# One decoder layer step: gated attention, convolution, SGU and MLP branches

A Trainium2 kernel in Tile, and a series of changes to it. Each change is traced through the code, then its result is given.

The kernel runs one decoder layer over 320 tokens, 256 prompt and 64 sample, held as 128-row tiles. Weights stream in halves of 256 rows by 512 columns: a sync-queue DMA fills `wraw`, ScalarE rounds it into `whi`, VectorE puts the residue in `wlo`, and TensorE adds three products per block into PSUM tiles of tag `main`. Attention, convolution set-up, normalisation and cache work are queued per half in `side` by `spread` and `later`, and `fill` pops them in list order between matmul blocks; `pace` emits the convolution taps. `after` and `run_delayed` hold back parts of such a step by a number of fills, so that a chain over several engines is emitted in stages. Reads and writes of each tile order the engines, and tiles of one tag share slots, so a new tile's first write waits for the old tile's last access.

## The inputs

The reference program's inputs, by name, type and shape:

~~~text
x_prompt: float32 [1, 256, 2048]
x_sample: float32 [8, 8, 2048]
mem_prompt: float32 [1, 256, 2048]
cache_mem_k: float32 [1, 8, 256, 4, 256]
cache_mem_v: float32 [1, 8, 256, 4, 256]
state_conv: float32 [1, 8, 30, 1024]
attn_norm_g: float32 [1, 2048]
w_in: float32 [1, 2048, 11264]
b_gate: float32 [1, 6144]
sgu_ln_g: float32 [1, 1024]
sgu_ln_b: float32 [1, 1024]
sgu_w: float32 [1, 8, 128, 128]
sgu_b: float32 [1, 8, 128]
w_a_out: float32 [1, 1024, 2048]
conv_w: float32 [1, 31, 1024]
conv_b: float32 [1, 1024]
conv_ln_g: float32 [1, 1024]
conv_ln_b: float32 [1, 1024]
w_b_out: float32 [1, 1024, 2048]
mem_norm_g: float32 [1, 2048]
w_mem_kv: float32 [1, 2048, 2048]
w_c_out: float32 [1, 1024, 2048]
w_o: float32 [1, 2048, 2048]
mlp_norm_g: float32 [1, 2048]
w_up: float32 [1, 2048, 8192]
w_down: float32 [1, 8192, 2048]
final_norm_g: float32 [2048]
~~~

## The kernel

This version passes the check below. Parts that the changes do not touch are left out, as marked.

~~~python
from collections import defaultdict
from contextlib import ExitStack
import concourse.bass as bass
import concourse.tile as tile
from concourse import mybir
from concourse.masks import make_identity
from concourse._compat import with_exitstack
F32 = mybir.dt.float32
F32R = mybir.dt.float32r
AF = mybir.ActivationFunctionType
ALU = mybir.AluOpType
AX = mybir.AxisListType
D = 2048
NP, NS, NT = 256, 64, 320
DEPTH_LOAD = 4
RAW_BUFS = 3
DEPTH_SPLIT = 2
EPS = 1e-6
CONV_PACE = 0.75
WARM = 5
class PacedVector:
    HALF = ("tensor_scalar", "tensor_copy")
    def __init__(self, engine):
        self.engine = engine
        self.spent = 0.0
    def __getattr__(self, name):
        fn = getattr(self.engine, name)
        def call(*args, **kw):
            out = kw["out"] if "out" in kw else args[0]
            n = out.size() // out.partition_size()
            self.spent += 0.08 + n * (0.0006 if name in self.HALF else 0.00105)
            return fn(*args, **kw)
        return call
@with_exitstack
def decoder_step_kernel(
    ctx: ExitStack,
    tc: tile.TileContext,
    x_prompt, x_sample, mem_prompt, cache_k, cache_v, state_conv,
    attn_g, w_in, b_gate, sgu_ln_g, sgu_ln_b, sgu_w, sgu_b, w_a_out,
    conv_w, conv_b, conv_ln_g, conv_ln_b, w_b_out, mem_g, w_kv,
    w_c_out, w_o, mlp_g, w_up, w_down, final_g,
    y_prompt, y_sample, out_k, out_v, out_hist_p, out_hist_s, out_chunk_v,
):
    nc = tc.nc
    V = PacedVector(nc.vector)
    pool = ctx.enter_context(tc.tile_pool(name="sb", bufs=1))
    psum = ctx.enter_context(tc.tile_pool(name="ps", bufs=1, space=bass.MemoryType.PSUM))
    counter = [0]
    def sb(shape, tag, dt=F32, bufs=1, name=None):
        counter[0] += 1
        return pool.tile(shape, dt, tag=tag, name=f"{name or tag}_{counter[0]}", bufs=bufs)
    def ps_main(shape):
        counter[0] += 1
        return psum.tile(shape, F32, tag="main", name=f"acc_{counter[0]}", bufs=6)
    def ps_misc(shape):
        counter[0] += 1
        return psum.tile(shape, F32, tag="misc", name=f"misc_{counter[0]}", bufs=2)
    def tmp():
        return sb([128, NT], "tr", bufs=3)
    def f32(ap):
        return ap.bitcast(F32)
    def split(hi, lo, src):
        nc.scalar.activation(hi, src, AF.Copy)
        V.tensor_tensor(out=lo, in0=src, in1=f32(hi), op=ALU.subtract)
    def split_scaled(hi, lo, src, g):
        nc.scalar.activation(hi, src, AF.Copy, scale=g)
        V.scalar_tensor_tensor(
            out=lo, in0=src, scalar=g, in1=f32(hi), op0=ALU.mult, op1=ALU.subtract
        )
    delayed = []
    clock = [0]
    def after(n, fn):
        delayed.append((clock[0] + n, fn))
    def run_delayed():
        clock[0] += 1
        due = [d for d in delayed if d[0] <= clock[0]]
        for d in due:
            delayed.remove(d)
            d[1]()
    def newton(r, v, t):
        V.tensor_tensor(out=t, in0=r, in1=r, op=ALU.mult)
        V.tensor_tensor(out=t, in0=t, in1=v, op=ALU.mult)
        V.tensor_scalar(t, t, -0.5, 1.5, op0=ALU.mult, op1=ALU.add)
        V.tensor_tensor(out=r, in0=r, in1=t, op=ALU.mult)
    def flush():
        while delayed:
            delayed.pop(0)[1]()
    def rstd_chain(v, r, t, sums, scale, then=None, gap=1, between=()):
        V.tensor_scalar(v, sums, scale, EPS, op0=ALU.mult, op1=ALU.add)
        def root():
            nc.scalar.activation(r, v, AF.Sqrt)
        def invert():
            V.reciprocal(r, r)
        def refine():
            newton(r, v, t())
            if then:
                then()
        for k, fn in enumerate((root, invert, refine)):
            if gap:
                after((k + 1) * gap, fn)
            else:
                fn()
                for other in between[k:k + 1]:
                    other()
    def rstd_row(v, sums, scale):
        r = sb([128, NT], "rstd")
        rstd_chain(v, r, tmp, sums, scale)
        return r
    def rstd_col(sums, scale, n=1, then=None, gap=1, between=()):
        c = sb([128, 3, 4], "rs", bufs=2)
        v, t, r = c[:, 0, :n], c[:, 1, :n], c[:, 2, :n]
        rstd_chain(v, r, lambda: t, sums, scale, then, gap, between)
        return r
    groups = []
    def add_group(src, k0, nk, n0, kind, key):
        groups.append(dict(src=src, k0=k0, nk=nk, n0=n0, kind=kind, key=key))
    win = w_in[0]
# ... lines 118 to 140 left out
    for f in range(4):
        for n in range(4):
            add_group(w_up[0], 0, 16, 2048 * f + 512 * n, "T", ("up", 4 * f + n))
        for n in range(4):
            add_group(w_down[0], 16 * f, 16, 512 * n, "T", ("down", 4 * f + n))
    halves = []
    first = {}
    for g in groups:
        first[g["key"]] = len(halves)
        for h in range(g["nk"] // 2):
            halves.append((g, h))
    NH = len(halves)
    ends = [h == g["nk"] // 2 - 1 and g["kind"] == "T" for g, h in halves]
    raws, parts = {}, {}
    issued = [0, 0, 0]
    def pieces(j):
        return (slice(0, 1), slice(1, 2)) if j == 0 else (slice(0, 2),)
    def load_to(i):
        while issued[0] <= min(i, NH - 1):
            j = issued[0]
            g, h = halves[j]
            t = sb([128, 2, 512], "wraw", bufs=RAW_BUFS, name="wraw")
            r0 = (g["k0"] + 2 * h) * 128
            src = g["src"][r0:r0 + 256, g["n0"]:g["n0"] + 512].rearrange("(k p) n -> p k n", p=128)
            for ks in pieces(j):
                nc.sync.dma_start(t[:, ks], src[:, ks])
            raws[j] = t
            issued[0] += 1
    def split_part(j, k):
        g, h = halves[j]
        hi, t = parts[j][:2]
        nc.scalar.activation(hi[:, k], t[:, k], AF.Copy, scale=col("attn_g", 2 * h + k))
    def residue_part(j, k):
        g, h = halves[j]
        hi, t, lo = parts[j]
        V.scalar_tensor_tensor(
            out=lo[:, k], in0=t[:, k], scalar=col("attn_g", 2 * h + k),
            in1=f32(hi[:, k]), op0=ALU.mult, op1=ALU.subtract,
        )
    def split_alloc(j):
        hi = sb([128, 2, 512], "whi", F32R, bufs=3, name="whi")
        parts[j] = [hi, raws.pop(j)]
    def residue_alloc(j):
        parts[j].append(sb([128, 2, 512], "wlo", F32R, bufs=3, name="wlo"))
    def split_to(i):
        while issued[1] <= min(i, NH - 1):
            j = issued[1]
            issued[1] += 1
            split_alloc(j)
            if halves[j][0]["src"] is win:
                for k in range(2):
                    split_part(j, k)
            else:
                nc.scalar.activation(parts[j][0], parts[j][1], AF.Copy)
    def residue_to(i):
        while issued[2] <= min(i, NH - 1):
            j = issued[2]
            issued[2] += 1
            residue_alloc(j)
            if halves[j][0]["src"] is win:
                for k in range(2):
                    residue_part(j, k)
            else:
                hi, t, lo = parts[j]
                V.tensor_tensor(out=lo, in0=t, in1=f32(hi), op=ALU.subtract)
    side = defaultdict(list)
    def spread(lo, hi, steps):
        slots = [i for i in range(lo, hi) if not ends[i]] or [lo]
        for s, fn in enumerate(steps):
            side[slots[s * len(slots) // len(steps)]].append(fn)
    def later(at, fn):
        side[at].append(fn)
    S = {}
    def prologue():
# ... lines 215 to 222 left out
        def x_load(c0, w):
            cs = slice(c0, c0 + w)
            nc.sync.dma_start(xn[:, :, cs], xp_v[:, :, cs])
            nc.sync.dma_start(xs[:, cs], xs_v[:, cs])
# ... lines 227 to 247 left out
        ):
            nc.gpsimd.dma_start(rest[r0:r0 + n, :], src[0].rearrange("(r c) -> r c", c=128))
            S["col"][name] = r0
            r0 += n
        vecs = sb([128, 120], "vecs")
        S["vecs"] = vecs
        vp = ps_misc([128, 512])
        nc.tensor.transpose(vp[:, :16], ag, ident[:16, :16])
        V.tensor_copy(vecs[:, 104:120], vp[:, :16])
        S["hh"] = sb([128, 16, NT], "HH", F32R, name="hh")
# ... lines 258 to 267 left out
        S["x_load"](1024, 512)
    def x_in_step(m):
        pt = ps_misc([128, 512])
        for a, p, c0 in S["toks"]:
            nc.tensor.transpose(
                pt[:, c0:c0 + p], a[:, 128 * m:128 * (m + 1)], S["ident"][:p, :p]
            )
        split(S["hh"][:, m], S["hl"][:, m], pt[:, :NT])
    def early_steps():
        ident = S["ident"]
        ss = {}
        def vec_step():
            vp = ps_misc([128, 512])
            nc.tensor.transpose(vp[:, :104], S["rest"], ident[:104, :104])
            nc.scalar.activation(S["vecs"][:, :104], vp[:, :104], AF.Copy)
            mask = sb([128, 4], "rowmask")
            V.tensor_reduce(
                mask, ident.rearrange("p (h b s) -> p b h s", h=4, b=4), axis=AX.XY, op=ALU.add
            )
            S["mask"] = mask
        def sq_step(c, i):
            a, p, c0 = S["toks"][i]
            d = sb([128, 512], "at", bufs=3)
            nc.scalar.activation(
                d[:p], a[:, 512 * c:512 * (c + 1)], AF.Square, accum_out=S["xss"][:p, i, c:c + 1]
            )
        def rstd_step():
            tot = sb([128, 3], "xst3")
            V.tensor_reduce(tot, S["xss"], axis=AX.X, op=ALU.add)
            ss["r"] = rstd_col(tot, 1.0 / D, 3, spread_step)
        def spread_step():
            for i, (a, p, c0) in enumerate(S["toks"]):
                b = ss[i] = sb([128, 128], "at", bufs=3)
                V.tensor_copy(b[:p], ss["r"][:p, i:i + 1].to_broadcast([p, 128]))
        def row_step():
            pr = ps_misc([128, 512])
            for i, (a, p, c0) in enumerate(S["toks"]):
                nc.tensor.matmul(pr[:, c0:c0 + p], ss[i][:p], ident[:p, :p], start=True, stop=True)
            S["rstd1"] = sb([128, NT], "rstd1")
            nc.scalar.activation(S["rstd1"], pr[:, :NT], AF.Copy)
        return (
            [lambda c=c, i=i: sq_step(c, i) for c in range(4) for i in range(3)],
            [rstd_step, row_step, vec_step],
        )
    def col(name, i):
        c = S["col"][name] + i
        return S["vecs"][:, c:c + 1]
    def conv_setup():
        ident = S["ident"]
        cx = [sb([128, 4, 590], "T3a", name="cx0"), sb([128, 4, 590], "T3b", name="cx1")]
        S["cx"] = cx
        S["dc"] = sb([128, 8, NT], "T6", name="dc")
        hist = sb([120, 2, 1024], "T4a", name="hist")
        cwn = sb([31, 1024], "T4b", name="cwn")
        for g in range(2):
            nc.sync.dma_start(
                hist[:, g], state_conv[0, 4 * g:4 * g + 4].rearrange("b t c -> (b t) c")
            )
        nc.sync.dma_start(cwn, conv_w[0])
        nc.sync.dma_start(out_hist_s[0, :, 0:14, :], state_conv[0, :, 8:22, :])
        for t in cx:
            nc.gpsimd.memset(t[:, :, 0:30], 0.0)
        cw = sb([128, 8, 31], "cw")
        S["cw"] = cw
        steps = []
        def cw_step():
            p = ps_misc([128, 8, 64])
            for ct in range(8):
                nc.tensor.transpose(
                    p[:, ct, :31], cwn[:, 128 * ct:128 * (ct + 1)], ident[:31, :31]
                )
            nc.scalar.activation(cw, p[:, :, :31], AF.Copy)
        steps.append(cw_step)
        def hist_step(ct):
            p = ps_misc([128, 2, 256])
            for g in range(2):
                nc.tensor.transpose(
                    p[:, g, :120], hist[:, g, 128 * ct:128 * (ct + 1)], ident[:120, :120]
                )
            dst = cx[ct // 4][:, ct % 4, 286:590].rearrange("p (b w) -> p b w", w=38)
            for g in range(2):
                nc.scalar.activation(
                    dst[:, 4 * g:4 * g + 4, 0:30],
                    p[:, g, :120].rearrange("p (b t) -> p b t", t=30), AF.Copy,
                )
        for ct in range(8):
            steps.append(lambda ct=ct: hist_step(ct))
        return steps
    def cx_of(ct):
        return S["cx"][ct // 4][:, ct % 4]
    def conv_step(ct, w):
# ... lines 359 to 361 left out
        os_ = S["dc"][:, ct, NP:NT].rearrange("p (b s) -> p b s", s=8)
        wc = S["cw"][:, ct, w:w + 1]
        for out, src in ((o, c[:, w:w + NP]), (os_, cs[:, :, w:w + 8])):
            if w == 0:
# ... lines 366 to 373 left out
        def prompt(g):
            p = ps_misc([128, 4, 128])
            for i in range(4):
                nc.tensor.transpose(p[:, i], cx_of(4 * g + i)[:, 158:286], ident)
            t = sb([128, 512], "at", bufs=3)
            nc.scalar.activation(t, p.rearrange("p a b -> p (a b)"), AF.Copy)
            nc.gpsimd.dma_start(out_hist_p[0, 0, :, 512 * g:512 * (g + 1)], t[98:128, :])
# ... lines 381 to 404 left out
        def sum_step(c0, c1):
            if c0 == 1:
                st["acc"] = sb([128, NT], "lnacc", name="lnacc")
                V.tensor_tensor(out=st["acc"], in0=dc[:, 0], in1=dc[:, 1], op=ALU.add)
                c0 = 2
            for c in range(c0, c1):
                V.tensor_tensor(out=st["acc"], in0=st["acc"], in1=dc[:, c], op=ALU.add)
        steps.append(lambda: sum_step(1, 4))
        steps.append(lambda: sum_step(4, 8))
        def mean_step():
            st["m"] = ps_misc([128, 512])
            nc.tensor.matmul(st["m"][:, :NT], S["ones"], st["acc"], start=True, stop=True)
            for c in range(4):
                V.tensor_tensor(out=dc[:, c], in0=dc[:, c], in1=st["m"][:, :NT], op=ALU.subtract)
        def mean2_step():
            for c in range(4, 8):
                V.tensor_tensor(out=dc[:, c], in0=dc[:, c], in1=st["m"][:, :NT], op=ALU.subtract)
        steps += [mean_step, mean2_step]
        def sq_step(c0, c1):
            for c in range(c0, c1):
                if c == 0:
                    nc.scalar.activation(st["acc"], dc[:, 0], AF.Square)
                else:
                    t = tmp()
                    nc.scalar.activation(t, dc[:, c], AF.Square)
                    V.tensor_tensor(out=st["acc"], in0=st["acc"], in1=t, op=ALU.add)
        for c in range(0, 8, 2):
            steps.append(lambda c=c: sq_step(c, c + 2))
        def var_step():
            v = ps_misc([128, 512])
            nc.tensor.matmul(v[:, :NT], S["ones"], st["acc"], start=True, stop=True)
            st["r"] = rstd_row(st["acc"], v[:, :NT], 1.0)
        steps.append(var_step)
        return steps, st
    def silu_step(c, st):
# ... lines 440 to 444 left out
        after(1, lambda: nc.scalar.activation(sg, z, AF.Sigmoid, bias=b, scale=g))
        def scale():
            V.tensor_scalar(z, z, g, b, op0=ALU.mult, op1=ALU.add)
            V.tensor_tensor(out=z, in0=z, in1=sg, op=ALU.mult)
        after(2, scale)
    def yb_step(c):
        if c == 0:
            S["yb"] = [sb([128, 8, NT], t, F32R, name="yb") for t in ("T4a", "T4b")]
        split(S["yb"][0][:, c], S["yb"][1][:, c], S["dc"][:, c])
# ... lines 454 to 467 left out
        def tr_step(g0):
            p = ps_misc([128, 4, 128])
            for i in range(4):
                nc.tensor.transpose(p[:, i], wn[:, g0 + i], ident)
            nc.scalar.activation(wT[:, g0:g0 + 4], p, AF.Copy)
# ... lines 473 to 484 left out
    def vnat_alloc():
        v01 = sb([128, 2, 1024], "T7", name="vnat01")
        v2b = sb([128, 2, 1024], "T4a", name="vnat2")
        S["vnat"] = (v01[:, 0], v01[:, 1], v2b[:, 0])
        S["sgub"] = v2b[:, 1].rearrange("p (g t) -> p g t", g=8)
        nc.gpsimd.dma_start(
            v2b[:, 1], sgu_b[0].rearrange("g t -> (g t)").partition_broadcast(128)
        )
    TOKW = (0, 128, 192)
    def v_tr_step(n, tt, tiles):
        p = ps_misc([128, 4, 128])
        for i in range(4):
            nc.tensor.transpose(p[:, i], tiles[i][:, TOKW[tt]:TOKW[tt] + 128], S["ident"])
        nc.scalar.activation(
            S["vnat"][tt][:, 512 * n:512 * (n + 1)], p.rearrange("p a b -> p (a b)"), AF.Copy
        )
    def v_ln_steps():
        vn = S["vnat"]
        st = {}
        def stats(tt):
            if tt == 0:
                st["mv"] = sb([128, 3, 2], "bnmv")
            bs = sb([128, 2, 6], "bnst", bufs=2)
            for i in range(2):
                V.bn_stats(bs[:, i], vn[tt][:, 512 * i:512 * (i + 1)])
            V.bn_aggr(st["mv"][:, tt], bs)
        def rstd():
            st["r"] = rstd_col(st["mv"][:, :, 1], 1.0, 3)
        def scale(tt, half):
            if tt == 0 and half == 0:
                flush()
# ... lines 516 to 558 left out
    def ya_step(g):
        if g == 0:
            flush()
            S["ya"] = sb([128, 2, 8, NT], "T2", F32R, name="ya")
        split(S["ya"][:, 0, g], S["ya"][:, 1, g], S["u"][:, g])
# ... lines 564 to 572 left out
    def mem_sq_step(i, t):
        for c in range(2):
            d = sb([128, 512], "at", bufs=3)
            src = S["mem"][i][:, t, 512 * c:512 * (c + 1)]
            acc = sb([128, 1], "ss", bufs=3)
            nc.scalar.activation(d, src, AF.Square, accum_out=acc)
            tot = S["mss"][:, 0, t:t + 1]
            if i == 0 and c == 0:
                V.tensor_copy(tot, acc)
            else:
                V.tensor_tensor(out=tot, in0=tot, in1=acc, op=ALU.add)
        if i == 1 and t == 1:
            S["mrstd"] = sb([128, 2], "mrstd")
# ... lines 586 to 588 left out
    def mem_tr_step(k):
        if k == 0:
            S["mh"] = sb([128, 16, 256], "T1", F32R, name="mh")
            S["ml"] = sb([128, 16, 256], "T2", F32R, name="ml")
        p = ps_misc([128, 2, 256])
        for t in range(2):
            nc.tensor.transpose(
                p[:, 0, 128 * t:128 * (t + 1)],
                S["mem"][k // 8][:, t, 128 * (k % 8):128 * (k % 8 + 1)], S["ident"],
            )
        split_scaled(S["mh"][:, k], S["ml"][:, k], p[:, 0], col("mem_g", k))
    def kT_step(n, t, kn):
        if n == 0 and t == 0:
            S["kT"] = sb([128, 8, 256], "T7", name="kT")
        p = ps_misc([128, 4, 128])
        for j in range(4):
            nc.tensor.transpose(p[:, j], kn[:, 128 * j:128 * (j + 1)], S["ident"])
        nc.scalar.activation(S["kT"][:, 4 * n:4 * n + 4, 128 * t:128 * (t + 1)], p, AF.Copy)
    def attn_prompt_steps(h):
        st = {}
        kt = (2 * h, 2 * h + 1)
        def scores():
            if h == 0:
                S["ob"] = sb([128, 2, 8, NT], "T2", F32R, name="ob")
            st["sc"] = ps_misc([128, 2, 256])
            for t in range(2):
                for j in range(2):
                    nc.tensor.matmul(
                        st["sc"][:, t], S["q"][:, kt[j], 128 * t:128 * (t + 1)],
                        S["kT"][:, kt[j]], start=(j == 0), stop=(j == 1),
                    )
            after(1, peak)
            after(2, soft)
            after(3, scale)
        def peak():
            mx = sb([128, 2], "mx", bufs=2)
            V.reduce_max(mx, st["sc"], axis=AX.X)
            st["nb"] = sb([128, 2], "nb", bufs=2)
            V.tensor_scalar(st["nb"], mx, -1.0 / 16, None, op0=ALU.mult)
        def soft():
            st["p"] = sb([128, 2, 256], "at", bufs=3)
            st["sm"] = sb([128, 2], "sm", bufs=2)
            for t in range(2):
                nc.scalar.activation(
                    st["p"][:, t], st["sc"][:, t], AF.Exp, bias=st["nb"][:, t:t + 1],
                    scale=1.0 / 16, accum_out=st["sm"][:, t:t + 1],
                )
        def scale():
            r = sb([128, 2], "rr", bufs=2)
            V.reciprocal(r, st["sm"])
            for t in range(2):
                V.tensor_scalar(st["p"][:, t], st["p"][:, t], r[:, t:t + 1], None, op0=ALU.mult)
        def tr():
            pp = ps_misc([128, 2, 256])
            for mt in range(2):
                for t in range(2):
                    nc.tensor.transpose(
                        pp[:, mt, 128 * t:128 * (t + 1)],
                        st["p"][:, t, 128 * mt:128 * (mt + 1)], S["ident"],
                    )
            st["pT"] = sb([128, 2, 256], "at", bufs=3)
            nc.scalar.activation(st["pT"], pp, AF.Copy)
        def pv():
            o = ps_misc([128, 2, 256])
            for j in range(2):
                for mt in range(2):
                    nc.tensor.matmul(
                        o[:, j], S["vn"][:, mt, 128 * kt[j]:128 * (kt[j] + 1)],
                        st["pT"][:, mt], start=(mt == 0), stop=(mt == 1),
                    )
            split(S["ob"][:, 0, 2 * h:2 * h + 2, 0:NP], S["ob"][:, 1, 2 * h:2 * h + 2, 0:NP], o)
        return [scores, tr, pv]
    cache_seq = []
    for g in range(2):
        cache_seq += [("k", 4 * g + b) for b in range(4)] + [("v", 4 * g + b) for b in range(4)]
    cache_tiles = {}
    cache_next = [0]
    def cache_load():
        j = cache_next[0]
        if j >= len(cache_seq):
            return
        cache_next[0] += 1
        kind, b = cache_seq[j]
        t = sb([128, 2, 1024], ("T7", "T4a")[j % 2], name="cache")
        src = (cache_k if kind == "k" else cache_v)[0, b].rearrange("m h d -> m (h d)")
        nc.gpsimd.dma_start(t, src.rearrange("(t p) c -> p t c", p=128))
        cache_tiles[(kind, b)] = t
    def attn_sample_steps(g):
        st = {}
        steps = []
        def tr_k(b, i):
            k = cache_tiles[("k", b)]
            if i == 0:
                st["kT"] = sb([128, 8, 256], "T4b", name="kTb")
            p = ps_misc([128, 2, 256])
            for j in range(2):
                for t in range(2):
                    kt = 2 * i + j
                    nc.tensor.transpose(
                        p[:, j, 128 * t:128 * (t + 1)], k[:, t, 128 * kt:128 * (kt + 1)], S["ident"]
                    )
            nc.scalar.activation(st["kT"][:, 2 * i:2 * i + 2], p, AF.Copy)
            if i == 3:
                cache_tiles.pop(("k", b))
                cache_load()
        def scores(b):
            sc = ps_misc([128, 512])
            for j in range(2):
                for h in range(4):
                    nc.tensor.matmul(
                        sc[32 * h:32 * h + 32, 0:256],
                        S["q"][:, 2 * h + j, NP + 32 * g:NP + 32 * g + 32],
                        st["kT"][:, 2 * h + j], start=(j == 0), stop=(j == 1),
                    )
            nb = sb([128, 2], "nb", bufs=2)
            sm = sb([128, 2], "sm", bufs=2)
            p = st["p"] = tmp()
            def peak():
                mx = sb([128, 2], "mx", bufs=2)
                V.reduce_max(mx[:, 0:1], sc[:, 0:256], axis=AX.X)
                V.tensor_scalar(nb[:, 0:1], mx[:, 0:1], -1.0 / 16, None, op0=ALU.mult)
            def soft():
                nc.scalar.activation(
                    p[:, 0:256], sc[:, 0:256], AF.Exp, bias=nb[:, 0:1], scale=1.0 / 16,
                    accum_out=sm[:, 0:1],
                )
            def scale():
                r = sb([128, 2], "rr", bufs=2)
                V.reciprocal(r[:, 0:1], sm[:, 0:1])
                V.tensor_scalar(
                    p[:, 0:256], p[:, 0:256], r[:, 0:1], S["mask"][:, b % 4:b % 4 + 1],
                    op0=ALU.mult, op1=ALU.mult,
                )
            after(1, peak)
            after(2, soft)
            after(3, scale)
        def tr_p(b):
            b4 = b % 4
            pp = ps_misc([128, 2, 256])
            for mt in range(2):
                nc.tensor.transpose(
                    pp[:, 0, 128 * mt:128 * (mt + 1)], st["p"][:, 128 * mt:128 * (mt + 1)], S["ident"]
                )
            if b4 % 2 == 0:
                st[("pT", b4 // 2)] = sb([128, 2, 256], "at", bufs=3)
            nc.scalar.activation(st[("pT", b4 // 2)][:, b4 % 2], pp[:, 0], AF.Copy)
        def pv(b):
            b4 = b % 4
            v = cache_tiles[("v", b)]
            if b4 == 0:
                st["o"] = ps_misc([128, 512])
            for mt in range(2):
                for h in range(4):
                    nc.tensor.matmul(
                        st["o"][32 * h:32 * h + 32, 0:256],
                        st[("pT", b4 // 2)][:, b4 % 2, 128 * mt + 32 * h:128 * mt + 32 * h + 32],
                        v[:, mt, 256 * h:256 * (h + 1)],
                        start=(b4 == 0 and mt == 0), stop=(b4 == 3 and mt == 1),
                    )
            cache_tiles.pop(("v", b))
            cache_load()
            if b4 == 3:
                st["os"] = tmp()
                nc.scalar.activation(st["os"][:, 0:256], st["o"][:, 0:256], AF.Copy)
        def fin():
            pp = ps_misc([128, 2, 256])
            for j in range(2):
                nc.tensor.transpose(
                    pp[:, j, 0:128], st["os"][:, 128 * j:128 * (j + 1)], S["ident"]
                )
            ob = S["ob"]
            for j in range(2):
                src = pp[:, j, 0:128].rearrange("p (h c) -> p h c", h=4)
                hi = ob[:, 0].rearrange("p (h j) t -> p h j t", j=2)[:, :, j, NP + 32 * g:NP + 32 * g + 32]
                lo = ob[:, 1].rearrange("p (h j) t -> p h j t", j=2)[:, :, j, NP + 32 * g:NP + 32 * g + 32]
                split(hi, lo, src)
        def T(b):
            return [lambda i=i: tr_k(b, i) for i in range(4)]
        def P(b):
            return [lambda: tr_p(b)]
        b0 = 4 * g
        steps += T(b0)
        for b in range(b0, b0 + 3):
            n = T(b + 1)
            steps += [lambda b=b: scores(b)] + n[:2] + P(b) + n[2:]
        v = [lambda b=b: pv(b) for b in range(b0, b0 + 4)]
        steps += [lambda: scores(b0 + 3)] + v[:2] + P(b0 + 3) + v[2:]
        return steps, fin
    def res_of(m):
        return S["res"][:, m]
    def x_back_step(m):
        if m == 0:
            S["res"] = sb([128, 16, NT], "T2", name="res")
        V.tensor_tensor(
            out=res_of(m), in0=f32(S["hh"][:, m]), in1=f32(S["hl"][:, m]), op=ALU.add
        )
    def mlp_rstd():
        p = ps_misc([128, 512])
        nc.tensor.matmul(p[:, :NT], S["ones"], S["sqacc"], start=True, stop=True)
        S["rstd2"] = rstd_row(S["sqacc"], p[:, :NT], 0.5)
    def final_load():
        S["fg"] = sb([128, D], "T7", name="fg")
        nc.gpsimd.dma_start(S["fg"], final_g.partition_broadcast(128))
        S["yn"] = [sb([128, D], t, name="yn") for t in ("T3a", "T3b", "T5")]
        S["fss"] = sb([128, 3, 8], "xss")
        V.memset(S["fss"], 0.0)
    def yn_of(tt):
        return S["yn"][tt]
    def final_step(n, tt):
        p = ps_misc([128, 4, 128])
        for i in range(4):
            nc.tensor.transpose(p[:, i], res_of(4 * n + i)[:, TOKW[tt]:TOKW[tt] + 128], S["ident"])
        flat = p.rearrange("p a b -> p (a b)")
        cs = slice(512 * n, 512 * (n + 1))
        d = sb([128, 512], "at", bufs=3)
        nc.scalar.activation(d, flat, AF.Square, accum_out=S["fss"][:, tt, n:n + 1])
        V.tensor_tensor(out=yn_of(tt)[:, cs], in0=flat, in1=S["fg"][:, cs], op=ALU.mult)
    def final_tile(m):
        p = (ps_misc if m % 2 else ps_main)([128, 512])
        for tt in range(3):
            nc.tensor.transpose(
                p[:, 128 * tt:128 * (tt + 1)], res_of(m)[:, TOKW[tt]:TOKW[tt] + 128], S["ident"]
            )
        return p
    def final_sums(m, p):
        for tt in range(3):
            src = p[:, 128 * tt:128 * (tt + 1)]
            acc = S["fss"][:, tt, 3 + m - 12:4 + m - 12]
            d = sb([128, 512], "at", bufs=3)[:, :128]
            nc.scalar.activation(d, src, AF.Square, accum_out=acc)
    def final_gain(m, p, tts=(0, 1, 2)):
        cs = slice(128 * m, 128 * (m + 1))
        for tt in tts:
            V.tensor_tensor(
                out=yn_of(tt)[:, cs], in0=p[:, 128 * tt:128 * (tt + 1)], in1=S["fg"][:, cs],
                op=ALU.mult,
            )
    def final_out(tiles):
        ss = sb([128, 3], "xst3")
        V.tensor_reduce(ss, S["fss"], axis=AX.X, op=ALU.add)
# ... lines 829 to 840 left out
        ):
# ... lines 842 to 850 left out
            else:
                nc.sync.dma_start(ys[:, cs], y[64:128])
    def operand(key, kk):
        kind = key[0]
        if kind in ("wA", "wC"):
            t = S[{"wA": "ya", "wC": "ob"}[kind]]
            return t[:, 0, kk], t[:, 1, kk]
        if kind == "wB":
            return S["yb"][0][:, kk], S["yb"][1][:, kk]
        if kind == "wo":
            return S["moh"][kk // 8][:, kk % 8], S["mol"][kk // 8][:, kk % 8]
        if kind == "up":
            return S["hh"][:, kk], S["hl"][:, kk]
        if kind == "down":
            return S["ah"][:, kk], S["al"][kk // 8][:, kk % 8]
        return S["hh"][:, kk], S["hl"][:, kk]
    gate = {}
    def act(out, in_, fn, **kw):
        nc.scalar.activation(out, in_, fn, **kw)
    def tt(out, in0, in1, op):
        V.tensor_tensor(out=out, in0=in0, in1=in1, op=op)
    def evac(key, mi, acc):
        kind, n = key
        a = acc[:, :NT]
# ... lines 875 to 882 left out
            def nonlin():
                tt(g, a, S["rstd1"], ALU.mult)
                if kind == "v":
                    act(g, g, AF.Gelu_apprx_tanh)
                elif kind == "glu_b":
                    act(g, g, AF.Sigmoid)
                else:
                    act(g, g, AF.Sigmoid, bias=col("b_gate", 16 * "ABC".index(kind[1]) + m))
# ... lines 891 to 899 left out
            def put():
                c = cx_of(m)
                tt(c[:, 30:286], a[:, :NP], g[:, :NP], ALU.mult)
                tt(
                    c[:, 286:590].rearrange("p (b w) -> p b w", w=38)[:, :, 30:38],
                    a[:, NP:].rearrange("p (b s) -> p b s", s=8),
                    g[:, NP:].rearrange("p (b s) -> p b s", s=8), ALU.mult,
                )
# ... lines 908 to 912 left out
            def gelu():
                tt(u, a, S["rstd1"], ALU.mult)
                act(u, u, AF.Gelu_apprx_tanh)
# ... lines 916 to 931 left out
            def merge():
                tt(mg, mg, g, ALU.add)
                act(hi, mg, AF.Copy)
# ... lines 935 to 942 left out
            def add():
                tt(r, r, a, ALU.add)
                act(hi, r, AF.Copy, scale=g)
                act(t, r, AF.Square)
            def lower():
                V.scalar_tensor_tensor(
                    out=lo, in0=r, scalar=g, in1=f32(hi), op0=ALU.mult, op1=ALU.subtract
                )
                if m:
                    tt(S["sqacc"], S["sqacc"], t, ALU.add)
# ... lines 953 to 959 left out
            def relu2():
                V.scalar_tensor_tensor(
                    out=t, in0=t, scalar=0.0, in1=t, op0=ALU.max, op1=ALU.mult
                )
                act(hi, t, AF.Copy)
# ... lines 965 to 971 left out
    def advance():
        for item in list(pending):
            item.pop(0)()
            if not item:
                pending.remove(item)
# ... lines 977 to 992 left out
    with tc.manual_schedule():
# ... lines 994 to 998 left out
        spread(0, 4, squares)
        later(4, stats[0])
        for fn in [lambda: None] * 3 + [stats[1]]:
            later(6, fn)
        later(7, stats[2])
        later(5, lambda: spread(8, 16, conv_setup()))
        taps = [(ct, w) for ct in range(8) for w in range(31)]
        ready = {0: first[("glu_a", 0)] + 9, 4: first[("glu_a", 1)] + 9}
        b0 = first[("glu_a", 1)] + 9
        later(b0, lambda: spread(b0 + 1, b0 + 9, conv_state_steps()))
        q0, kv0, u0, c0 = f[("q", 0)], f[("kv", 0)], f[("u", 0)], f[("gC", 0)]
        v0, w0, a1, g0 = f[("v", 0)], f[("wC", 0)], f[("gA", 0)], f[("gB", 0)]
        later(16, lambda: mem_load(0))
        later(17, lambda: mem_load(1))
        spread(q0 - 10, q0, [lambda i=i, t=t: mem_sq_step(i, t) for i in range(2) for t in range(2)])
        spread(q0, q0 + 16, [lambda k=k: mem_tr_step(k) for k in range(16)])
        def attn_begin():
            hs = [attn_prompt_steps(h) for h in range(4)]
            (s0, t0, v0_), (s1, t1, v1), (s2, t2, v2), (s3, t3, v3) = hs
            steps = [s0, s1, t0, t1, v0_, s2, v1, s3, t2, t3, v2, v3]
            def loads():
                cache_load()
                cache_load()
            nop = lambda: None
            a, fin_a = attn_sample_steps(0)
            b, fin_b = attn_sample_steps(1)
            steps += [loads, nop, nop] + a + b[:2] + [fin_a] + b[2:] + [nop, fin_b]
            spread(c0 + 1, v0 + 7, steps)
        later(c0, attn_begin)
        later(v0 + 7, vnat_alloc)
        later(v0 + 7, lambda: spread(v0 + 8, v0 + 15, sgu_setup()))
        later(w0 + 2, lambda: spread(w0 + 3, w0 + 13, v_ln_steps()))
        spread(w0 + 12, a1 + 6, [lambda g=g: mix_step(g) for g in range(8)])
        spread(a1 + 1, a1 + 9, [lambda g=g: ya_step(g) for g in range(8)])
        ln0 = g0 - 24
        def ln_begin():
            steps, st = conv_ln_steps()
            steps += [lambda: None] * 2 + [lambda c=c: silu_step(c, st) for c in range(8)]
            spread(ln0 + 1, g0, steps)
        later(ln0, ln_begin)
        spread(g0, g0 + 7, [lambda c=c: yb_step(c) for c in range(8)])
        wo0 = f[("wo", 0)]
        spread(wo0, wo0 + 32, [lambda m=m: x_back_step(m) for m in range(16)])
        up0 = f[("up", 0)]
        later(up0 + 3, mlp_rstd)
        later(up0 + 40, final_load)
        for n in range(3):
            d0 = f[("down", 12 + n)] + 8
            spread(d0, d0 + 3, [lambda n=n, tt=tt: final_step(n, tt) for tt in range(3)])
        backlog = 0.0
        def span(i):
            return 3.2 if halves[i][0]["kind"] == "T" else 2.6
        def pace(i, p, n):
            while taps and i >= ready[taps[0][0] // 4 * 4]:
                late = i >= ln0 or (taps[0][0] < 4 and i >= u0 + 6)
                if not late and backlog + V.spent > CONV_PACE * span(i) * (p + 1) / n:
                    break
                conv_step(*taps.pop(0))
        def fill(i, p, n, busy):
            run_delayed()
            k = -(-len(side[i]) // (n - p))
            for _ in range(k):
                side[i].pop(0)()
            if not busy:
                pace(i, p, n)
        accs, last_tiles = {}, {}
        for i, (g, h) in enumerate(halves):
            if i:
                load_to(i + DEPTH_LOAD)
            V.spent = 0.0
            if i:
                split_to(i + DEPTH_SPLIT)
                residue_to(i + DEPTH_SPLIT - 1)
            key = g["key"]
            hi, _, lo = parts.pop(i)
            last = h == g["nk"] // 2 - 1
            if i == 0:
                for mi in range(4):
                    accs[mi] = ps_main([128, 512])
                for k in range(2):
                    for xs_, ws in ((0, hi), (1, hi), (0, lo)):
                        for mi in range(4):
                            nc.tensor.matmul(
                                accs[mi][:, :NT], ws[:, k, 128 * mi:128 * (mi + 1)],
                                operand(key, k)[xs_], start=(k == 0 and xs_ == 0 and ws is hi),
                                stop=False,
                            )
                    x_in_step(2 + 2 * k)
                    x_in_step(3 + 2 * k)
                    split_to(1 + k)
                    residue_to(1 + k)
                    if k == 0:
                        load_to(4)
                        S["x_load"](1536, 512)
            elif g["kind"] == "T":
                for mi in range(4):
                    if h == 0:
                        accs[mi] = ps_main([128, 512])
                    a = accs[mi][:, :NT]
                    ms = slice(128 * mi, 128 * (mi + 1))
                    for k in range(2):
                        kk = 2 * h + k
                        xh, xl = operand(key, kk)
                        nc.tensor.matmul(a, hi[:, k, ms], xh, start=(kk == 0), stop=False)
                        nc.tensor.matmul(a, hi[:, k, ms], xl, start=False, stop=False)
                        nc.tensor.matmul(
                            a, lo[:, k, ms], xh, start=False, stop=(last and k == 1)
                        )
                    if last:
                        stages = evac(key, mi, accs[mi])
                        stages.pop(0)()
                        advance()
                        if stages:
                            pending.append(stages)
                        if i == NH - 1:
                            for m in {1: (12,), 2: (13,), 3: (14, 15)}.get(mi, ()):
                                last_tiles[m] = final_tile(m)
                                final_sums(m, last_tiles[m])
                                if m > 12:
                                    final_gain(m - 1, last_tiles[m - 1])
                    if mi == (3 if last else 1):
                        residue_to(i + DEPTH_SPLIT)
                    if not last:
                        advance()
                    fill(i, mi, 4, last)
            else:
                for t in range(2):
                    if h == 0:
                        accs[t] = ps_main([128, 512])
                    ms = slice(128 * t, 128 * (t + 1))
                    for k in range(2):
                        kk = 2 * h + k
                        mh, ml = S["mh"][:, kk, ms], S["ml"][:, kk, ms]
                        nc.tensor.matmul(accs[t], mh, hi[:, k], start=(kk == 0), stop=False)
                        nc.tensor.matmul(accs[t], mh, lo[:, k], start=False, stop=False)
# ... lines 1134 to 1148 left out
_INS = ['x_prompt', 'x_sample', 'mem_prompt', 'cache_mem_k', 'cache_mem_v', 'state_conv', 'attn_norm_g',
# ... lines 1150 to 1152 left out
_OUTS = [((1, 256, 2048), 'float32'), ((8, 8, 2048), 'float32'), ((1, 1, 256, 4, 256), 'float32'),
         ((1, 1, 256, 4, 256), 'float32'), ((1, 1, 30, 1024), 'float32'), ((1, 8, 30, 1024), 'float32'),
         ((1, 8, 8, 1024), 'float32')]
def kernel(**inputs):
# ... lines 1157 to 1163 left out
    for name in _INS:
        a = _np.ascontiguousarray(inputs[name])
        arrays[f"in_{name}_dram"] = a
        args.append(nc.dram_tensor(f"in_{name}_dram", a.shape, _mybir.dt.from_np(a.dtype), kind="ExternalInput").ap())
    for i, (shape, dtype) in enumerate(_OUTS):
        dt = _mybir.dt.from_np(_np.dtype(dtype))
        args.append(nc.dram_tensor(f"out_{i}_dram", shape, dt, kind="ExternalOutput").ap())
# ... lines 1171 to 1176 left out
~~~

## The check

Each version is built for the chip and then run in the instruction-level simulator with its race detector on. The run must end, and the outputs must be finite and agree with the reference within bounds. A version can fail by a data race (a PSUM bank conflict among them), a semaphore race, a deadlock, NaN or inf, wrong values, a read of memory that it has not written, or a refusal by the build. The simulator fills memory that was never written with NaN and refuses most reads of bytes that still belong to an earlier tile. Tile gives a tile its slot at its first write; tiles of one tag take their slots in the order in which the code first writes them, while other ready work may be reordered; a deadlock over slots is found when the kernel is built.

## Change 1, to the kernel above

~~~diff
--- before.py
+++ after.py
@@ -166,16 +166,22 @@
                 nc.sync.dma_start(t[:, ks], src[:, ks])
             raws[j] = t
             issued[0] += 1
+    def columns(j, k):
+        raw, tiles = parts[j][1][:, k], [p[:, k] for p in parts[j][::2]]
+        if halves[j][0]["key"][0] == "q":
+            raw = raw.rearrange("p (i j) -> p j i", j=2)
+            tiles = [p.rearrange("p (j i) -> p j i", j=2) for p in tiles]
+        return [raw] + tiles
     def split_part(j, k):
         g, h = halves[j]
-        hi, t = parts[j][:2]
-        nc.scalar.activation(hi[:, k], t[:, k], AF.Copy, scale=col("attn_g", 2 * h + k))
+        t, hi = columns(j, k)[:2]
+        nc.scalar.activation(hi, t, AF.Copy, scale=col("attn_g", 2 * h + k))
     def residue_part(j, k):
         g, h = halves[j]
-        hi, t, lo = parts[j]
+        t, hi, lo = columns(j, k)
         V.scalar_tensor_tensor(
-            out=lo[:, k], in0=t[:, k], scalar=col("attn_g", 2 * h + k),
-            in1=f32(hi[:, k]), op0=ALU.mult, op1=ALU.subtract,
+            out=lo, in0=t, scalar=col("attn_g", 2 * h + k), in1=f32(hi),
+            op0=ALU.mult, op1=ALU.subtract,
         )
     def split_alloc(j):
         hi = sb([128, 2, 512], "whi", F32R, bufs=3, name="whi")
@@ -601,8 +607,9 @@
         if n == 0 and t == 0:
             S["kT"] = sb([128, 8, 256], "T7", name="kT")
         p = ps_misc([128, 4, 128])
+        heads = kn.rearrange("p (h i j) -> p h j i", h=2, j=2)
         for j in range(4):
-            nc.tensor.transpose(p[:, j], kn[:, 128 * j:128 * (j + 1)], S["ident"])
+            nc.tensor.transpose(p[:, j], heads[:, j // 2, j % 2], S["ident"])
         nc.scalar.activation(S["kT"][:, 4 * n:4 * n + 4, 128 * t:128 * (t + 1)], p, AF.Copy)
     def attn_prompt_steps(h):
         st = {}
@@ -670,25 +677,29 @@
         cache_next[0] += 1
         kind, b = cache_seq[j]
         t = sb([128, 2, 1024], ("T7", "T4a")[j % 2], name="cache")
-        src = (cache_k if kind == "k" else cache_v)[0, b].rearrange("m h d -> m (h d)")
-        nc.gpsimd.dma_start(t, src.rearrange("(t p) c -> p t c", p=128))
         cache_tiles[(kind, b)] = t
+        if kind == "v":
+            src = cache_v[0, b].rearrange("m h d -> m (h d)")
+            nc.gpsimd.dma_start(t, src.rearrange("(t p) c -> p t c", p=128))
+            return
+        rows = t.rearrange("p t (m h e) -> p (t m h) e", m=4, h=4)
+        src = cache_k[0, b].rearrange("(k m) h (q e) -> q k (m h) e", k=32, q=4)
+        for q in range(4):
+            nc.sync.dma_start(rows[32 * q:32 * (q + 1)], src[q])
     def attn_sample_steps(g):
         st = {}
         steps = []
         def tr_k(b, i):
-            k = cache_tiles[("k", b)]
+            rows = cache_tiles[("k", b)].rearrange(
+                "p t (m h i j) -> p h j (t m) i", m=4, h=4, j=2
+            )
             if i == 0:
                 st["kT"] = sb([128, 8, 256], "T4b", name="kTb")
-            p = ps_misc([128, 2, 256])
-            for j in range(2):
-                for t in range(2):
-                    kt = 2 * i + j
-                    nc.tensor.transpose(
-                        p[:, j, 128 * t:128 * (t + 1)], k[:, t, 128 * kt:128 * (kt + 1)], S["ident"]
-                    )
-            nc.scalar.activation(st["kT"][:, 2 * i:2 * i + 2], p, AF.Copy)
-            if i == 3:
+            for kt in range(4 * i, 4 * i + 4):
+                V.transpose(
+                    st["kT"][:, kt].rearrange("p (k m) -> p m k", k=32), rows[:, kt // 2, kt % 2]
+                )
+            if i == 1:
                 cache_tiles.pop(("k", b))
                 cache_load()
         def scores(b):
@@ -763,7 +774,7 @@
                 lo = ob[:, 1].rearrange("p (h j) t -> p h j t", j=2)[:, :, j, NP + 32 * g:NP + 32 * g + 32]
                 split(hi, lo, src)
         def T(b):
-            return [lambda i=i: tr_k(b, i) for i in range(4)]
+            return [lambda i=i: tr_k(b, i) for i in range(2)]
         def P(b):
             return [lambda: tr_p(b)]
         b0 = 4 * g
@@ -1095,7 +1106,8 @@
                     if h == 0:
                         accs[mi] = ps_main([128, 512])
                     a = accs[mi][:, :NT]
-                    ms = slice(128 * mi, 128 * (mi + 1))
+                    c = 2 * (mi % 2) + mi // 2 if key[0] == "q" else mi
+                    ms = slice(128 * c, 128 * (c + 1))
                     for k in range(2):
                         kk = 2 * h + k
                         xh, xl = operand(key, kk)
~~~

Cached keys are loaded by four sync-queue DMAs per batch and transposed in 32×32 blocks on VectorE, with the `q` weight columns and the prompt keys regrouped by even and odd dimension. Two things are to be checked: whether `S["q"]` and both forms of `kT` hold each head's dimensions in the same order, and whether the block transposes put the key rows in `st["kT"]` in the order `pv` expects.

For `q`, `columns` moves raw column `2*i + j` of the 512 to position 256j + i. A group holds two heads of 256, so the 128-wide blocks 0 to 3 are head 0 even, head 1 even, head 0 odd, head 1 odd. `c = 2 * (mi % 2) + mi // 2` visits 0, 2, 1, 3, so `q` tile 2h + j holds dimensions 2x + j of head h at partition x. `kT_step` transposes `heads[:, j // 2, j % 2]`, the same head, parity and x.

In the cache tile, partition 32q + k holds key row 8k + 4t + m and dimensions 64q + e. Four DMAs of 32 partitions by 32·64 values fill all of it. The Trainium skill's VectorE page says its transpose works on separate 32×32 blocks, so with e = 2i + j an element goes to partition 32q + i, dimension 2(32q + i) + j: the order of `q`.

The output view `"p (k m) -> p m k"` puts it at column 8k + 4t + m, the key row itself. `tr_p` cuts these 256 columns at 128, and `v` is loaded as `"(t p) c -> p t c"`, row 128t + p, so `pv` pairs equal rows.

Verdict: it passes the check.

Result: the version passed the check.

## Change 2, on top of change 1

This one passes the check and is taken as given; some later changes start from it.

~~~diff
--- before.py
+++ after.py
@@ -18,8 +18,9 @@
 EPS = 1e-6
 CONV_PACE = 0.75
 WARM = 5
+QUARTER = (0, 1)
 class PacedVector:
-    HALF = ("tensor_scalar", "tensor_copy")
+    RATE = {"tensor_scalar": 0.0006, "tensor_copy": 0.0006, "transpose": 0.0023}
     def __init__(self, engine):
         self.engine = engine
         self.spent = 0.0
@@ -28,7 +29,7 @@
         def call(*args, **kw):
             out = kw["out"] if "out" in kw else args[0]
             n = out.size() // out.partition_size()
-            self.spent += 0.08 + n * (0.0006 if name in self.HALF else 0.00105)
+            self.spent += 0.08 + n * self.RATE.get(name, 0.00105)
             return fn(*args, **kw)
         return call
 @with_exitstack
@@ -684,8 +685,11 @@
             return
         rows = t.rearrange("p t (m h e) -> p (t m h) e", m=4, h=4)
         src = cache_k[0, b].rearrange("(k m) h (q e) -> q k (m h) e", k=32, q=4)
+        at = max(S["half"] + 1, S.get("quarter", 0))
         for q in range(4):
-            nc.sync.dma_start(rows[32 * q:32 * (q + 1)], src[q])
+            part = slice(32 * q, 32 * (q + 1))
+            later(at + (q + QUARTER[b > 1]) // 2, lambda q=q, p=part: nc.sync.dma_start(rows[p], src[q]))
+        S["quarter"] = at + 2
     def attn_sample_steps(g):
         st = {}
         steps = []
@@ -695,11 +699,11 @@
             )
             if i == 0:
                 st["kT"] = sb([128, 8, 256], "T4b", name="kTb")
-            for kt in range(4 * i, 4 * i + 4):
+            for kt in range(2 * i, 2 * i + 2):
                 V.transpose(
                     st["kT"][:, kt].rearrange("p (k m) -> p m k", k=32), rows[:, kt // 2, kt % 2]
                 )
-            if i == 1:
+            if i == 3:
                 cache_tiles.pop(("k", b))
                 cache_load()
         def scores(b):
@@ -774,7 +778,7 @@
                 lo = ob[:, 1].rearrange("p (h j) t -> p h j t", j=2)[:, :, j, NP + 32 * g:NP + 32 * g + 32]
                 split(hi, lo, src)
         def T(b):
-            return [lambda i=i: tr_k(b, i) for i in range(2)]
+            return [lambda i=i: tr_k(b, i) for i in range(4)]
         def P(b):
             return [lambda: tr_p(b)]
         b0 = 4 * g
@@ -1033,7 +1037,7 @@
             nop = lambda: None
             a, fin_a = attn_sample_steps(0)
             b, fin_b = attn_sample_steps(1)
-            steps += [loads, nop, nop] + a + b[:2] + [fin_a] + b[2:] + [nop, fin_b]
+            steps += [loads] + [nop] * 8 + a + [nop, nop, fin_a] + [nop] * 5 + b + [nop, fin_b]
             spread(c0 + 1, v0 + 7, steps)
         later(c0, attn_begin)
         later(v0 + 7, vnat_alloc)
@@ -1077,6 +1081,7 @@
             if i:
                 load_to(i + DEPTH_LOAD)
             V.spent = 0.0
+            S["half"] = i
             if i:
                 split_to(i + DEPTH_SPLIT)
                 residue_to(i + DEPTH_SPLIT - 1)
~~~

## Change 3, on top of change 2

~~~diff
--- before.py
+++ after.py
@@ -1111,8 +1111,7 @@
                     if h == 0:
                         accs[mi] = ps_main([128, 512])
                     a = accs[mi][:, :NT]
-                    c = 2 * (mi % 2) + mi // 2 if key[0] == "q" else mi
-                    ms = slice(128 * c, 128 * (c + 1))
+                    ms = slice(128 * mi, 128 * (mi + 1))
                     for k in range(2):
                         kk = 2 * h + k
                         xh, xl = operand(key, kk)
~~~

The matmul loop takes the weight column block `mi` for every group, dropping the reordering of blocks used for `q`. Two things are to be checked: whether the block that `ms` selects, given the column order that `columns` writes into `whi` and `wlo`, is the one belonging to `q` tile `4 * n + mi`, and whether `S["q"][:, 2 * h + j]` pairs with the same head and dimensions in both forms of `kT`.

`columns` still writes raw column `2*i + j` of a `q` half to position 256j + i of `whi` and `wlo`. A group is two heads of 256 columns, so i = 128·head + d//2. The four blocks of 128 therefore hold, in order, head 0 even, head 1 even, head 0 odd and head 1 odd dimensions. `ms = slice(128 * mi, 128 * (mi + 1))` takes block `mi`, so `accs[1]` gets head 1 even and `accs[2]` gets head 0 odd. Tiles 4n and 4n + 3 are right; tiles 4n + 1 and 4n + 2 are exchanged.

Both score loops contract `S["q"][:, 2 * h + j]` with tile `2 * h + j` of a `kT`. `kT_step` fills that tile with head h, parity j from `heads[:, j // 2, j % 2]`, and `tr_k` does the same from `rows[:, kt // 2, kt % 2]`. For the first head of a group, j = 1 thus multiplies the other head's even query dimensions by its own odd key dimensions; for the second head, j = 0 does the reverse.

Every score of the prompt and of the samples has one wrong half-sum, so `y_prompt` and `y_sample` come out finite and wrong. The key, value and convolution outputs do not read `q`.

Verdict: it gives wrong values.

Result: the version gave wrong values.

~~~text
output 0 (1, 256, 2048): relative error 9.462e-01 (under 2e-2 is asked for); farthest at (0, 121, 491): 18.478683471679688 for -23.011186599731445
output 1 (8, 8, 2048): relative error 3.235e-01 (under 2e-2 is asked for); farthest at (6, 3, 1334): -17.585607528686523 for 0.9822709560394287
output 2 (1, 1, 256, 4, 256): relative error 8.342e-07 (under 2e-2 is asked for); farthest at (0, 0, 19, 0, 75): -24.449602127075195 for -24.44952392578125
output 3 (1, 1, 256, 4, 256): relative error 8.337e-07 (under 2e-2 is asked for); farthest at (0, 0, 109, 1, 34): -25.172773361206055 for -25.17284393310547
output 4 (1, 1, 30, 1024): relative error 9.101e-07 (under 2e-2 is asked for); farthest at (0, 0, 17, 420): 2.5088324546813965 for 2.508826971054077
[cut]
~~~

## Change 4, on top of change 1

~~~diff
--- before.py
+++ after.py
@@ -607,9 +607,8 @@
         if n == 0 and t == 0:
             S["kT"] = sb([128, 8, 256], "T7", name="kT")
         p = ps_misc([128, 4, 128])
-        heads = kn.rearrange("p (h i j) -> p h j i", h=2, j=2)
         for j in range(4):
-            nc.tensor.transpose(p[:, j], heads[:, j // 2, j % 2], S["ident"])
+            nc.tensor.transpose(p[:, j], kn[:, 128 * j:128 * (j + 1)], S["ident"])
         nc.scalar.activation(S["kT"][:, 4 * n:4 * n + 4, 128 * t:128 * (t + 1)], p, AF.Copy)
     def attn_prompt_steps(h):
         st = {}
@@ -781,7 +780,7 @@
         steps += T(b0)
         for b in range(b0, b0 + 3):
             n = T(b + 1)
-            steps += [lambda b=b: scores(b)] + n[:2] + P(b) + n[2:]
+            steps += [lambda b=b: scores(b)] + n[:1] + P(b) + n[1:]
         v = [lambda b=b: pv(b) for b in range(b0, b0 + 4)]
         steps += [lambda: scores(b0 + 3)] + v[:2] + P(b0 + 3) + v[2:]
         return steps, fin
~~~

`kT_step` transposes contiguous 128-column blocks of the prompt keys, and `tr_p` moves to between the two `tr_k` steps of the next batch. Two things are to be checked: whether the dimension order in the prompt `S["kT"]` matches that of `S["q"]` in `attn_prompt_steps`, and whether the delayed `scale` has run on `st["p"]` before `tr_p` reads it.

`kT_step` now transposes `kn[:, 128 * j:128 * (j + 1)]`. With two heads of 256 columns in `kn`, prompt tile 2h + j holds dimension 128j + x of head h at partition x. `columns` and `c = 2 * (mi % 2) + mi // 2` are unchanged, so `S["q"][:, 2h + j]` holds dimension 2x + j there. `attn_prompt_steps` multiplies the two partition by partition: at j = 0, x = 1 query dimension 2 meets key dimension 1, and at x = 127 dimension 254 meets 127. Only x = 0 of j = 0 and x = 127 of j = 1 agree, 2 of 256 terms, so the prompt scores are wrong.

`scores(b)` queues `scale` with `after(3, scale)`, and `tr_p(b)` is two entries later in a list of 58. The kernel above runs `t0` two entries after `s0` on an equal chain in a list of 74, which works only if those two fall in different halves, hence with at least 37 slots. At 58 entries a half then takes at most two, at fills 0 and 1 of four, so `tr_p` is three or more fills behind and `scale` is emitted first.

The samples read `tr_k`'s own `st["kT"]`, in the order of `q`, so the wrong softmax reaches `y_prompt` alone.

Verdict: it gives wrong values.

Result: the version gave wrong values.

~~~text
output 0 (1, 256, 2048): relative error 9.934e-01 (under 2e-2 is asked for); farthest at (0, 152, 491): -17.734113693237305 for 22.026859283447266
output 1 (8, 8, 2048): relative error 2.121e-06 (under 2e-2 is asked for); farthest at (6, 6, 1146): 10.31053352355957 for 10.310614585876465
output 2 (1, 1, 256, 4, 256): relative error 8.342e-07 (under 2e-2 is asked for); farthest at (0, 0, 19, 0, 75): -24.449602127075195 for -24.44952392578125
output 3 (1, 1, 256, 4, 256): relative error 8.337e-07 (under 2e-2 is asked for); farthest at (0, 0, 109, 1, 34): -25.172773361206055 for -25.17284393310547
output 4 (1, 1, 30, 1024): relative error 9.101e-07 (under 2e-2 is asked for); farthest at (0, 0, 17, 420): 2.5088324546813965 for 2.508826971054077
[cut]
~~~

## Change 5, to the kernel above

~~~diff
--- before.py
+++ after.py
@@ -280,7 +280,8 @@
             vp = ps_misc([128, 512])
             nc.tensor.transpose(vp[:, :104], S["rest"], ident[:104, :104])
             nc.scalar.activation(S["vecs"][:, :104], vp[:, :104], AF.Copy)
-            mask = sb([128, 4], "rowmask")
+            S["keep"] = sb([128, 8], "keep")
+            mask = S["keep"][:, 0:4]
             V.tensor_reduce(
                 mask, ident.rearrange("p (h b s) -> p b h s", h=4, b=4), axis=AX.XY, op=ALU.add
             )
@@ -292,7 +293,7 @@
                 d[:p], a[:, 512 * c:512 * (c + 1)], AF.Square, accum_out=S["xss"][:p, i, c:c + 1]
             )
         def rstd_step():
-            tot = sb([128, 3], "xst3")
+            tot = sb([128, 3], "ss", bufs=3)
             V.tensor_reduce(tot, S["xss"], axis=AX.X, op=ALU.add)
             ss["r"] = rstd_col(tot, 1.0 / D, 3, spread_step)
         def spread_step():
@@ -327,7 +328,7 @@
         nc.sync.dma_start(out_hist_s[0, :, 0:14, :], state_conv[0, :, 8:22, :])
         for t in cx:
             nc.gpsimd.memset(t[:, :, 0:30], 0.0)
-        cw = sb([128, 8, 31], "cw")
+        cw = sb([128, 8, 31], "rstd")
         S["cw"] = cw
         steps = []
         def cw_step():
~~~

The row mask becomes a slice of a new `keep` tile, the `tot` sums move to tag `ss`, and the convolution weights `cw` move to tag `rstd`. Two things are to be checked: whether every `conv_step` read of `S["cw"]` is emitted before `rstd_row` first writes a tile of tag `rstd`, and whether `tot` is read for the last time before its `ss` slot is reused.

`cw` holds 8·31 = 248 values per partition and `rstd_row`'s tile 320, so they fit one slot of tag `rstd`, `bufs=1`. `cw_step` writes `cw` in the steps spread over halves 8 to 14; `conv_step` reads it through `wc`. The next tile of the tag comes in `var_step`, where `root`, queued by `after`, makes the first write. `var_step` follows both `sum_step` entries, which read all eight `dc[:, c]`. The taps build those rows, and from `ln0` on `late` lets `pace` pop them without its budget. All 248 taps are thus emitted before `var_step`, and the slot passes on only after their reads.

`tot` is written in `rstd_step`, at half 4. `rstd_chain` reads `sums` in its first statement, `V.tensor_scalar(v, sums, ...)`, which is not delayed; `root`, `invert` and `refine` use `v`, `r` and `t`. The tag `ss` has three slots, and `mem_sq_step` allocates its eight `acc` tiles from it only once the memory loads of halves 16 and 17 exist. `tot` has no reader left by then.

The mask is `S["keep"][:, 0:4]`, written whole by `tensor_reduce`; `S["mask"][:, b % 4:b % 4 + 1]` stays inside it, and columns 4 to 7 are never read.

Verdict: it passes the check.

Result: the version passed the check.

## Change 6, on top of change 2

~~~diff
--- before.py
+++ after.py
@@ -694,15 +694,17 @@
         st = {}
         steps = []
         def tr_k(b, i):
-            rows = cache_tiles[("k", b)].rearrange(
-                "p t (m h i j) -> p h j (t m) i", m=4, h=4, j=2
-            )
+            k = cache_tiles[("k", b)]
             if i == 0:
                 st["kT"] = sb([128, 8, 256], "T4b", name="kTb")
-            for kt in range(2 * i, 2 * i + 2):
-                V.transpose(
-                    st["kT"][:, kt].rearrange("p (k m) -> p m k", k=32), rows[:, kt // 2, kt % 2]
-                )
+            p = ps_misc([128, 2, 256])
+            for j in range(2):
+                for t in range(2):
+                    kt = 2 * i + j
+                    nc.tensor.transpose(
+                        p[:, j, 128 * t:128 * (t + 1)], k[:, t, 128 * kt:128 * (kt + 1)], S["ident"]
+                    )
+            nc.scalar.activation(st["kT"][:, 2 * i:2 * i + 2], p, AF.Copy)
             if i == 3:
                 cache_tiles.pop(("k", b))
                 cache_load()
~~~

`tr_k` goes back to TensorE transposes into PSUM followed by a ScalarE copy, while the quartered key loads and the regrouped `q` columns stay. Two things are to be checked: whether the cache tile's layout as loaded by `cache_load` is the one that `k[:, t, 128 * kt:128 * (kt + 1)]` assumes, and whether the dimension order in `st["kT"]` matches that of `S["q"]`.

`cache_load` still writes a key tile by quarters: partition 32q + k holds, at `t` and `(m h e)`, key row 8k + 4t + m, head h, dimensions 64q + e. The slice `k[:, t, 128 * kt:128 * (kt + 1)]` is cut for a tile whose partition is key row 128t + p and whose columns are 256h + d. In the quartered tile these 128 columns are m = `kt // 2` and two heads, `2 * (kt % 2)` and the next, 64 values each. After the transpose, column 128t + 32q + k of `st["kT"][:, 0]` is row 8k + 4t. Columns 0 and 32 are then both key row 0, with dimensions 0 to 63 and 64 to 127.

`scores` contracts `S["q"][:, 2 * h + j]`, which holds dimension 2x + j of head h at partition x, with `st["kT"][:, 2 * h + j]`. In tile 0 of the latter, partitions 0 to 63 are head 0 and 64 to 127 are head 1. At x = 1 query dimension 2 meets key dimension 64q + 1. The orders of heads, dimensions and key columns all differ.

The four quarters cover the tile, so values stay finite, and the softmax weighs the rows of `v` by meaningless scores: `y_sample` is wrong. The prompt uses `S["kT"]` from `kT_step` and is untouched.

Verdict: it gives wrong values.

Result: the version gave wrong values.

~~~text
output 0 (1, 256, 2048): relative error 4.008e-06 (under 2e-2 is asked for); farthest at (0, 210, 1366): -3.2709450721740723 for -3.270684242248535
output 1 (8, 8, 2048): relative error 3.437e-01 (under 2e-2 is asked for); farthest at (6, 3, 699): 3.166154146194458 for 18.312177658081055
output 2 (1, 1, 256, 4, 256): relative error 8.342e-07 (under 2e-2 is asked for); farthest at (0, 0, 19, 0, 75): -24.449602127075195 for -24.44952392578125
output 3 (1, 1, 256, 4, 256): relative error 8.337e-07 (under 2e-2 is asked for); farthest at (0, 0, 109, 1, 34): -25.172773361206055 for -25.17284393310547
output 4 (1, 1, 30, 1024): relative error 9.101e-07 (under 2e-2 is asked for); farthest at (0, 0, 17, 420): 2.5088324546813965 for 2.508826971054077
[cut]
~~~
